# A change to a kernel

A Trainium2 kernel in raw Bass. Each change is traced through the code before it is run; then its result is given, and at the end why.

## The inputs

From the reference program:

~~~python
D_MODEL = 1024
BATCH = 1
SEQ = 256
DEPTH = 2
N_EVEN = (DEPTH + 1) // 2
N_ODD = DEPTH // 2
N_SUB = 3
RMS_EPS = 1e-6
FFN_RES = 0.5
D_FF = ((8 * D_MODEL // 3 + 127) // 128) * 128
POOL_WINDOWS = (2, 4, 8, 16)
POOL_GROUPS = len(POOL_WINDOWS)
POOL_DIM = D_MODEL // 2
POOL_GROUP_DIM = POOL_DIM // POOL_GROUPS
D_SSM = D_MODEL
SSD_HEADDIM = 64
SSD_HEADS = D_SSM // SSD_HEADDIM
SSD_GROUPS = 2
D_STATE = 128
CONV_K = 4
CONV_DIM = D_SSM + 2 * SSD_GROUPS * D_STATE
SSD_CHUNK = 128
IN_AB = POOL_DIM + D_SSM + CONV_DIM + SSD_HEADS
OUT_AB = POOL_DIM + D_SSM
MLA_HEADS = 16
QK_NOPE = 64
QK_ROPE = 32
V_DIM = 64
Q_LORA = 768
KV_LORA = 256
IN_MLA = Q_LORA + KV_LORA + QK_ROPE
ROPE_THETA = 10000.0
Q_BLOCK = 128
DEPTH_2 = 1
MEM_LEN = 256
HEAD_DIM = 64
N_HEADS = D_MODEL // HEAD_DIM
N_KV_GROUPS = 4
HEADS_PER_GROUP = N_HEADS // N_KV_GROUPS
CMP_BLOCK = 32
CMP_STRIDE = 16
SEL_BLOCK = 64
SEL_TOP_N = 16
WINDOW = 512
SEL_Q_CHUNK = 16
CONV_CH = D_MODEL
CONV_WIDTH = 31
def setup_inputs(seed=0):
    out = dict(first_inputs(seed))
    for name, value in second_inputs(seed + 1).items():
        if name != "x":
            out[name + "_2"] = value
    return out
def setup_inputs(seed=0):
    import zlib
    import numpy as np
    out = dict(_drawn_inputs(seed))
    spreads = {}
    factors = {'pool_scale': 6.117,
     'ssd_conv_b': 7.591,
     'ssd_d': 8.0,
     'ssd_norm_g': 4.305,
     'mla_q_norm_g': 8.0,
     'mla_kv_norm_g': 8.0,
     'norm_mix_g_2': 6.385,
     'conv_dw_b_2': 11.392,
     'conv_ln_g_2': 23.351,
     'conv_ln_b_2': 21.917,
     'cmp_pos_2': 3.568,
     'norm_x_g_2': 168.146,
     'norm_ffn_g_2': 11.502,
     'final_norm_g_2': 22.836}
    for name, (base, spread) in spreads.items():
        noise = np.random.default_rng([zlib.crc32(name.encode()), seed]).standard_normal(out[name].shape)
        drawn = base * np.exp(spread * noise) if base else spread * noise
        out[name] = __import__('jax').numpy.asarray(drawn.astype(out[name].dtype))
    for name, factor in factors.items():
        out[name] = (out[name] * factor).astype(out[name].dtype)
    return out
~~~

## The kernel

This version passes the check below. Parts that the changes do not touch are left out, as marked.

~~~python
from contextlib import ExitStack
import math
import numpy as np
import concourse.bass as bass
from concourse import mybir
F32 = mybir.dt.float32
F32R = mybir.dt.float32r
I32 = mybir.dt.int32
ALU = mybir.AluOpType
ACT = mybir.ActivationFunctionType
AX = mybir.AxisListType.X
P = 128
D = 1024
L = 256
QT = L // P
KT = D // P
FF = 2816
FT = FF // P
FG = FT // 2
# ... lines 20 to 32 left out
CONST = [("ident", 128), ("upper", 128), ("ssd_mask", 128), ("causal", 256), ("ones", 128), ("sel", 1),
# ... lines 34 to 43 left out
N_BLOCKS = 5 * FG * 6 + (1 + 16 + 8) + 12 + (1 + 8 + 6 + 3 + 4 + 8) + (1 + 16 + 8 + 2 + 2 + 2 + 2 + 2 + 2 + 8 + 8 + 8 + 8) \
    + (8 + 8 + 8 + 8)
BY_TILE = 368
def build(nc, a):
    n_stream = N_BLOCKS
    ctx = ExitStack()
    with ctx:
# ... lines 51 to 57 left out
            def up(self, by=1):
                self.n += by
                return by
# ... lines 61 to 84 left out
        ps = [ctx.enter_context(nc.psum_tensor(f"ps{i}", [P, 512], F32)) for i in range(8)]
# ... lines 86 to 88 left out
        def cs(name, lo=0, hi=None, rows=P):
            s, e = CST[name]
            return cst[0:rows, s + lo:(e if hi is None else s + hi)]
        def sm(name, lo=0, hi=None, rows=slice(0, P)):
            s, e = SML[name]
            return small[rows, s + lo:(e if hi is None else s + hi)]
        def ar(at, *shape, parts=slice(0, P)):
            n = int(np.prod(shape))
            assert at + n <= AW, (at, shape)
# ... lines 98 to 103 left out
        ident = cs("ident")
        V, A, T, G = Count("vector_steps"), Count("scalar_steps"), Count("tensor_steps"), Count("pool_steps")
        landed = [sem(f"block_landed{i}") for i in range(RING)]
        pair_bias = [sem(f"pair_bias_landed{i}") for i in range(3)]
        hi_done, lo_done, used = sem("block_hi_done"), sem("block_lo_done"), sem("block_used")
# ... lines 109 to 118 left out
        E, VE, TE, GE = nc.scalar, nc.vector, nc.tensor, nc.gpsimd
        blocks = {"pe": 0, "hi": 0, "lo": 0}
# ... lines 121 to 151 left out
        def _(sp):
# ... lines 153 to 156 left out
            def in_order(lo, hi):
                with sp.Fori(lo, hi) as i:
# ... lines 159 to 182 left out
        def _(pool):
            for dst, src in ((cols[:, :], a["cols"]), (cst[:, :], a["const"])):
                pool.dma_start(dst, src).then_inc(first_in.sem, first_in.up(16))
            for dst, src in ((x[:, :, :], a["x"].rearrange("(q p) d -> p q d", p=P)),
# ... lines 187 to 189 left out
                pool.dma_start(dst, src).then_inc(inputs.sem, inputs.up(16))
# ... lines 191 to 194 left out
        PRE = 4
        modp = ar(1616, MODC)
        mraw = [[ar(2128 + (2 * pair + half) * 4 * MODC, 4, MODC) for half in range(2)] for pair in range(3)]
        def mod_pair(c):
            return c % 3 if isinstance(c, int) and c < PRE else 1
        def mod_load(act, half, c, extra=0):
            if isinstance(c, int) and c < 3:
                pass
            elif isinstance(c, int) and c <= PRE:
# ... lines 204 to 210 left out
        def mod_landings(c):
            if isinstance(c, int) and c < PRE:
                return 16 * (c // 3 + 1)
            return c * 16 - 16 * (PRE - 2)
# ... lines 215 to 228 left out
        def mod_turn(pe, c, first=False):
# ... lines 230 to 232 left out
            for j in range(4):
                last = TE.matmul(ps[7][:, j:j + 1], modp[:, j * P:(j + 1) * P], cs("ones", 0, 1), start=True, stop=True)
# ... lines 235 to 248 left out
        def bias_tables():
            @block.tensor
            def _(pe):
                pe.wait_ge(V.sem, V.n)
                pe.wait_ge(G.sem, G.n)
                pe.wait_ge(inputs.sem, inputs.n)
                TE.matmul(ps[0][0:16, :], relx, oh, start=True, stop=True).then_inc(T.sem, T.up())
                for q in range(QT):
                    for n in range(N_CMP):
                        d0 = 256 + q * P - (16 * n + 31)
                        last = TE.matmul(ps[1][:, (q * 16 + n) * 16:(q * 16 + n + 1) * 16], ohd[:, d0:d0 + P],
                                         relx[0:32, :], start=True, stop=True)
                last.then_inc(T.sem, T.up())
            @block.vector
            def _(dve):
                dve.wait_ge(T.sem, T.n)
                dve.wait_ge(used, blocks["pe"])
                VE.tensor_copy(u_keep[:, :], ps[0][0:16, 0:384]).then_inc(V.sem, V.up())
                for q in range(QT):
                    VE.tensor_copy(biasc[:, q, 0:N_CMP, :],
                                     ps[1][:, q * 256:q * 256 + N_CMP * 16].rearrange("p (n h) -> p n h", h=16)).then_inc(V.sem, V.up())
        def normalize(src, dst, src_ready, landed_first=None):
            pooled = {}
            halves = (slice(0, 512), slice(512, 1024))
            for q in range(QT):
# ... lines 274 to 281 stand in the diff
                        act.wait_ge(V.sem, src_ready[q, f])
                        E.activation(dst(q)[:, fs], src(q)[:, fs], ACT.Square, scale=1.0 / 32,
                                       accum_out=st[:, 2 * q + f:2 * q + f + 1]).then_inc(A.sem, A.up())
                @block.gpsimd
                def _(pool):
                    pool.wait_ge(A.sem, A.n)
                    GE.tensor_scalar(st[:, 8 + q:9 + q], st[:, 2 * q:2 * q + 1], st[:, 2 * q + 1:2 * q + 2], EPS,
                                       ALU.add, ALU.add).then_inc(G.sem, G.up())
                    pool.wait_ge(G.sem, G.n)
                    GE.tensor_tensor(st[:, 16 + q:17 + q], st[:, 8 + q:9 + q], st[:, 60:61], ALU.pow).then_inc(G.sem, G.up())
                pooled[q] = G.n
            @block.vector
            def _(dve):
                for q in range(QT):
                    dve.wait_ge(G.sem, pooled[q])
                    for f, fs in enumerate(halves):
                        VE.tensor_scalar(dst(q)[:, fs], src(q)[:, fs], st[:, 16 + q:17 + q], None, ALU.mult).then_inc(V.sem, V.up())
                        src_ready[q, f] = V.n
        XN = AW - 2048
        first_norm = {(q, f): V.n for q in range(QT) for f in range(2)}
        for c in range(PRE):
# ... lines 303 to 327 left out
        def _(act):
            for half in range(2):
                mod_load(act, half, PRE, extra=8 * PRE)
# ... lines 331 to 333 left out
        def turn(src, n_kt, segs=None, scale=None, shift=None, kt0=0, dst=None, ready=None, done=False, mods_before=0):
            src_ready = ready or {(q, f): V.n for q in range(QT) for f in range(2)}
            if segs and segs[0] == (0, D):
                if not done:
                    normalize(src, dst, src_ready)
                src = dst
            elif segs:
                n = len(segs)
                @block.scalar
                def _(act):
                    act.wait_ge(V.sem, V.n)
                    act.wait_ge(A.sem, A.n)
                    for q in range(QT):
                        for s, (b, e) in enumerate(segs):
                            E.activation(dst(q)[:, b:e], src(q)[:, b:e], ACT.Square,
                                           accum_out=st[:, q * n + s:q * n + s + 1]).then_inc(A.sem, A.up())
                @block.vector
                def _(dve):
                    dve.wait_ge(A.sem, A.n)
                    for q in range(QT):
                        for s, (b, e) in enumerate(segs):
                            i = q * n + s
                            VE.tensor_scalar(st[:, 8 + i:9 + i], st[:, i:i + 1], 1.0 / (e - b), EPS,
                                               ALU.mult, ALU.add).then_inc(V.sem, V.up())
                @block.gpsimd
                def _(pool):
                    pool.wait_ge(V.sem, V.n)
                    GE.tensor_tensor(st[:, 16:16 + 2 * n], st[:, 8:8 + 2 * n],
                                       st[:, 60:61].to_broadcast([P, 2 * n]), ALU.pow).then_inc(G.sem, G.up())
                @block.vector
                def _(dve):
                    dve.wait_ge(G.sem, G.n)
                    for q in range(QT):
                        for s, (b, e) in enumerate(segs):
                            i = q * n + s
                            VE.tensor_scalar(dst(q)[:, b:e], src(q)[:, b:e], st[:, 16 + i:17 + i], None, ALU.mult).then_inc(V.sem, V.up())
                        for f in range(2):
                            src_ready[q, f] = V.n
                src = dst
            def pair_slot(kt):
                return (tmp if kt < 4 else act_s)[:, (kt // 2) % 2, :]
# ... lines 375 to 401 stand in the diff
                        dve.wait_ge(T.sem, turned_at[kt])
                        dve.wait_ge(A.sem, entry[1])
                        if done and kt == 0:
                            dve.wait_ge(V.sem, entry[0])
                        if scale is None:
                            VE.tensor_copy(slot, bank).then_inc(V.sem, V.up())
                        elif shift is None:
                            VE.tensor_scalar(slot, bank, scale(kt), None, ALU.mult).then_inc(V.sem, V.up())
                        else:
                            VE.tensor_scalar(slot, bank, scale(kt), shift(kt), ALU.mult, ALU.add).then_inc(V.sem, V.up())
                    emptied[kt] = V.n
                else:
                    @block.scalar
                    def _(act):
                        act.wait_ge(T.sem, turned_at[kt])
                        act.wait_ge(V.sem, entry[0])
                        if scale is None:
                            E.activation(slot, bank, ACT.Copy).then_inc(A.sem, A.up())
                        elif shift is None:
                            E.activation(slot, bank, ACT.Copy, scale=scale(kt)).then_inc(A.sem, A.up())
                        else:
                            E.activation(slot, bank, ACT.Identity, scale=scale(kt), bias=shift(kt)).then_inc(A.sem, A.up())
                    emptied[kt] = A.n
            def split_pair(kt):
                src2 = pair_slot(kt)
                hi2 = t_hi[:, kt0 + kt:kt0 + kt + 2, :].rearrange("p a b -> p (a b)")
                @block.scalar
                def _(act):
                    act.wait_ge(V.sem, emptied[kt])
                    act.wait_ge(A.sem, emptied[kt + 1])
                    E.activation(hi2, src2, ACT.Copy).then_inc(A.sem, A.up())
                hi_step[kt] = hi_step[kt + 1] = A.n
            def split_rest(kt):
                src2 = pair_slot(kt)
                hi2 = t_hi[:, kt0 + kt:kt0 + kt + 2, :].rearrange("p a b -> p (a b)")
                lo2 = t_lo[:, kt0 + kt:kt0 + kt + 2, :].rearrange("p a b -> p (a b)")
                @block.vector
                def _(dve):
# ... lines 440 to 448 stand in the diff
                if kt:
                    split_rest(kt - 2)
            split_rest(n_kt - 2)
            turned["at"] = (V.n, A.n)
            pay_splits()
        def split_T(src, kt, n):
            @block.scalar
            def _(act):
                act.wait_ge(V.sem, V.n)
                act.wait_ge(T.sem, T.n)
                act.wait_ge(used, blocks["pe"])
                E.activation(t_hi[:, kt:kt + n, :].rearrange("p a b -> p (a b)"), src, ACT.Copy).then_inc(A.sem, A.up())
            @block.vector
            def _(dve):
                dve.wait_ge(A.sem, A.n)
                VE.tensor_tensor(t_lo[:, kt:kt + n, :].rearrange("p a b -> p (a b)"), src,
                                   t_hi[:, kt:kt + n, :].rearrange("p a b -> p (a b)").bitcast(F32), ALU.subtract).then_inc(V.sem, V.up())
            for k in range(kt, kt + n):
                kt_ready[k] = (V.n, A.n)
        rows_made = [0]
        gate_diag = ar(AW - 1024, KT, P)
        def gate_start(kind):
            rows_made[0] += 1
            @block.vector
            def _(dve):
# ... lines 474 to 479 left out
                VE.tensor_tensor(gate_diag, ident.unsqueeze(1).to_broadcast([P, KT, P]),
                                 modc[:, kind[0]:kind[0] + 8].unsqueeze(2).to_broadcast([P, KT, P]),
                                 ALU.mult).then_inc(diag_made, 1)
        def gate_products(pe):
            pe.wait_ge(diag_made, rows_made[0])
            for k in range(2):
                last = TE.matmul(ps[6 + k][:, :], cs("ones"),
# ... lines 487 to 492 left out
        def triple(out, xh, xl, wh, wl, w_first, start, stop):
            for i, (xx, ww) in enumerate(((xh, wh), (xl, wh), (xh, wl))):
                lhs, rhs = (ww, xx) if w_first else (xx, ww)
                last = TE.matmul(out, lhs, rhs, start=start and i == 0, stop=stop and i == 2)
            return last
        def rows_product(n_kt, width, kt0=0, kind=None, put_off=False, chained=False, tile_of=None):
# ... lines 499 to 502 left out
            n_blk = -(-n_kt // per)
# ... lines 504 to 507 left out
            for group in groups:
                blocks["pe"] += len(group)
                @block.tensor
                def _(pe):
# ... lines 512 to 514 left out
                    for q in range(QT):
                        qs = slice(q * P, (q + 1) * P)
# ... lines 517 to 519 left out
                        for i in group:
# ... lines 521 to 523 left out
                            for j in range(min(per, n_kt - i * per)):
# ... lines 525 to 528 left out
                                for f in range(hv):
                                    ws = slice(j * width + f * 512, j * width + f * 512 + wd)
                                    last = triple(ps[q * 2 + f][:, 0:wd], t_hi[:, tile(k), qs], t_lo[:, tile(k), qs],
                                                  w_hi[:, s, ws], w_lo[:, s, ws], False, k == 0, k == n_kt - 1)
# ... lines 533 to 542 left out
                if kind is not None and group[0] == 1:
                    gate_start(kind)
                if kind is not None and group[0] == 3:
# ... lines 546 to 553 left out
        def narrow_product(n, bank):
            h = blocks["pe"]
            blocks["pe"] += 1
            s = h % RING
            fresh = turned["at"] == (V.n, A.n)
            turned["at"] = (V.n, A.n + 1) if fresh else (0, 0)
            @block.tensor
            def _(pe):
                if not fresh:
                    pe.wait_ge(V.sem, V.n)
                    pe.wait_ge(A.sem, A.n)
                pe.wait_ge(lo_done, h + 1)
                for k in range(KT):
                    if fresh:
                        pe.wait_ge(V.sem, kt_ready[k][0])
                        pe.wait_ge(A.sem, kt_ready[k][1])
                    ws = slice(k * n, (k + 1) * n)
                    last = triple(bank[0:n, 0:L], t_hi[:, k, :], t_lo[:, k, :], w_hi[:, s, ws], w_lo[:, s, ws], True,
                                  k == 0, k == KT - 1)
                last.then_inc(used, 1)
            next_split()
            @block.scalar
            def _(act):
                act.wait_ge(T.sem, T.n)
                act.wait_ge(used, blocks["pe"])
                act.wait_ge(V.sem, V.n)
                E.activation(tmp[0:n, 0, 0:L], bank[0:n, 0:L], ACT.Copy).then_inc(A.sem, A.up())
            acc_free[0] = acc_free[1] = (V.n, A.n)
# ... lines 582 to 593 left out
        def narrow_turn(n, bank):
            @block.tensor
            def _(pe):
                pe.wait_ge(A.sem, A.n)
                for q in range(QT):
                    last = TE.transpose(bank[:, q * n:(q + 1) * n], tmp[0:n, 0, q * P:(q + 1) * P], ident[0:n, 0:n])
                last.then_inc(T.sem, T.up())
        def columns_product(n_tiles, evac, chained=False):
            fresh = turned["at"] == (V.n, A.n)
            for pair in range(n_tiles // 2):
# ... lines 604 to 611 left out
                            if pair >= 2 or chained:
                                pe.wait_ge(V.sem, bank_free[pair % 2][0])
                                pe.wait_ge(A.sem, bank_free[pair % 2][1])
                            elif not fresh:
                                pe.wait_ge(V.sem, V.n)
                                pe.wait_ge(A.sem, A.n)
                        pe.wait_ge(lo_done, h + 1)
                        wv_hi = w_hi[:, s, :].rearrange("p (k c) -> p k c", c=P)
                        wv_lo = w_lo[:, s, :].rearrange("p (k c) -> p k c", c=P)
                        for k in range(KT):
                            if pair == 0 and half == 0 and fresh:
                                pe.wait_ge(V.sem, kt_ready[k][0])
                                pe.wait_ge(A.sem, kt_ready[k][1])
                            last = triple(bank[:, half * L:(half + 1) * L], t_hi[:, k, :], t_lo[:, k, :],
                                          wv_hi[:, k, :], wv_lo[:, k, :], True, k == 0, k == KT - 1)
                        last.then_inc(used, 1)
                    if half == 0:
                        next_split()
                at_v, at_a = V.n, A.n
# ... lines 631 to 645 stand in the diff
            A0, V0 = A.n, V.n
            fresh = turned["at"] == (V.n, A.n)
            def slot(j):
                return (h0 + j) % RING
            def pe_body(pe, i, first, last_body, mod):
                for t in range(2):
                    for which in range(2):
                        j = 2 * t + which
                        pe.wait_ge(lo_done, h0 + j + 1 + RING * i)
                        if which == 0 and not (first and call == 0):
                            pe.wait_ge(gated, hb + 2 * i + (t - 1))
                        wh = w_hi[:, slot(j), :].rearrange("p (k c) -> p k c", c=P)
                        wl = w_lo[:, slot(j), :].rearrange("p (k c) -> p k c", c=P)
                        for k in range(KT):
                            if first and j == 0 and fresh:
                                pe.wait_ge(V.sem, kt_ready[k][0])
                                pe.wait_ge(A.sem, kt_ready[k][1])
                            last = triple(ps[4 + t][:, which * L:(which + 1) * L], t_hi[:, k, :], t_lo[:, k, :],
                                          wh[:, k, :], wl[:, k, :], True, k == 0, k == KT - 1)
                        last.then_inc(used, 1)
                        if last_body and t == 0 and which == 0 and residual is not None:
                            gate_products(pe)
                if last_body:
                    for q in range(QT):
                        qs = slice(q * P, (q + 1) * P)
                        for t in range(2):
# ... lines 672 to 675 left out
                            for f in range(2):
                                fs = slice(f * 512, (f + 1) * 512)
                                last = triple(ps[2 * q + f][:, :], g_hi[:, t, qs], g_lo[:, t, qs],
                                              w_hi[:, slot(j), fs], w_lo[:, slot(j), fs], False, False, t == 1)
                            if q == 1:
                                last.then_inc(used, 1)
                        if q == 0:
                            last.then_inc(T.sem, T.up())
                            acc_step[0] = T.n
                            if mod is not None:
                                if residual is not None:
# ... lines 687 to 689 left out
                for t in range(2):
# ... lines 691 to 693 left out
                    for q in range(QT):
                        qs = slice(q * P, (q + 1) * P)
                        for f in range(2):
                            fs = slice(f * 512, (f + 1) * 512)
                            last = triple(ps[2 * q + f][:, :], g_hi[:, t, qs], g_lo[:, t, qs],
                                          w_hi[:, slot(j), fs], w_lo[:, slot(j), fs], False,
                                          first and t == 0, last_body and t == 1)
                    last.then_inc(used, 1)
                    if t == 0 and mod is not None:
                        mod_turn(pe, mod)
            def hi_next(act, i, j, static):
# ... lines 705 to 710 left out
                s = slot(j)
# ... lines 712 to 714 left out
            def lo_next(dve, i, j, static):
# ... lines 716 to 721 left out
                s = slot(j)
# ... lines 723 to 725 left out
            def act_body(act, i, static, mod, more):
                for t in range(2):
                    hi_next(act, i, 2 * t, static)
                    if t == 0 and static and i == FG - 1 and residual is not None:
                        gate_keep(act, residual)
# ... lines 731 to 735 left out
                    if mod is not None and more:
                        mod_load(act, t, mod + 1)
                if not (static and i == FG - 1):
                    hi_next(act, i, 4, static)
                    hi_next(act, i, 5, static)
            def dve_body(dve, i, static, mod):
                for t in range(2):
                    if mod is not None:
                        mod_products(dve, mod, range(4 * t, 4 * t + 2))
                    lo_next(dve, i, 2 * t, static)
                    if mod is not None:
# ... lines 747 to 754 left out
                late = static and i == FG - 1
                if not late:
                    lo_next(dve, i, 4, static)
                if mod is not None:
# ... lines 759 to 761 left out
            def emit(lo, hi, mod_of):
                loop = hi - lo > 1
                @block.tensor
                def _(pe):
                    if lo == 0 and not fresh:
                        pe.wait_ge(V.sem, V0)
                        pe.wait_ge(A.sem, A0)
                    if loop:
                        with pe.Fori(lo, hi) as i:
                            pe_body(pe, i, False, False, mod_of(i))
                    else:
                        pe_body(pe, lo, lo == 0, lo == FG - 1, mod_of(lo))
                @block.scalar
                def _(act):
                    if loop:
                        with act.Fori(lo, hi) as i:
                            act_body(act, i, False, mod_of(i), True)
                    else:
                        m = mod_of(lo)
                        act_body(act, lo, True, m, m is not None and lo + 1 < n_mod)
                @block.vector
                def _(dve):
                    if loop:
                        with dve.Fori(lo, hi) as i:
                            dve_body(dve, i, False, mod_of(i))
                    else:
                        dve_body(dve, lo, True, mod_of(lo))
            def with_mod(i):
                return i + mod0
            def no_mod(i):
                return None
            if n_mod:
                blocks["hi"] = h0 + RING
                emit(0, 1, with_mod)
                if n_mod == FG:
                    emit(1, FG - 1, with_mod)
                    if residual is not None:
                        gate_start(residual)
                    emit(FG - 1, FG, with_mod)
                else:
                    emit(1, n_mod - 1, with_mod)
                    emit(n_mod - 1, n_mod, with_mod)
                    for i in range(n_mod, FG):
                        if i == FG - 1 and residual is not None:
                            gate_start(residual)
                        emit(i, i + 1, no_mod)
            else:
                emit(0, 1, no_mod)
                emit(1, FG - 1, no_mod)
                if residual is not None:
                    gate_start(residual)
                emit(FG - 1, FG, no_mod)
# ... lines 814 to 819 stand in the diff
            for q in range(QT):
                @block.vector
                def _(dve):
                    if q == 0:
                        dve.wait_ge(T.sem, acc_step[0])
                        dve.wait_ge(A.sem, A.n)
                    else:
                        dve.wait_ge(T.sem, T.n)
                        dve.wait_ge(used, blocks["pe"])
                    product = (tmp if q == 0 else act_s)
                    if kind is not None:
                        dve.wait_ge(row_kept, rows_made[0])
                        for f in range(2):
                            VE.tensor_tensor(product[:, f, :], ps[2 * q + f][:, :], grow[:, f * 512:(f + 1) * 512],
                                               ALU.mult).then_inc(V.sem, V.up())
                    for f in range(2):
                        fs = slice(f * 512, (f + 1) * 512)
                        if kind is not None:
                            dve.wait_ge(V.sem, V.n - 1)
# ... lines 839 to 842 left out
        def norm_x(gain, mods=None, ready=None, mods_before=0):
            if mods is not None:
# ... lines 845 to 853 left out
                turn(lambda q: x[:, q, :], KT, [(0, D)], lambda k: sg[:, k:k + 1], lambda k: modc[:, sh + k:sh + k + 1],
                     dst=lambda q: ar(XN, QT, D)[:, q, :], ready=ready or dict(x_ready), done=ready is not None,
                     mods_before=mods_before)
            else:
                turn(lambda q: x[:, q, :], KT, [(0, D)], lambda k: gain(k, 1), None,
                     dst=lambda q: ar(XN, QT, D)[:, q, :], ready=dict(x_ready))
        def mod_at(layer, which):
            return layer * 72 + which * 8
        owed[0] = RING - 2
        norm_x(lambda k, n: col("norm_g", k, n), (mod_at(0, 0), mod_at(0, 1)), ready=first_norm, mods_before=PRE)
        ffn(0, FG, PRE, (mod_at(0, 2), 0.5))
        norm_x(lambda k, n: col("norm_g", 8 + k, n), (mod_at(0, 3), mod_at(0, 4)), mods_before=PRE + FG)
        xb = ar(0, 12, 259)
        xc = ar(3108, 12, L)
        up = ar(6180, 4, 272)
        zt = ar(7268, QT, D)
        xdt, xde = ar(0, QT, D), ar(2048, D)
        xs = ar(9316, QT, D)
        ys = ar(11364, QT, D)
        btok = ar(13412, 2, P)
        s0 = 13668
        dtr, dtm, dte, dtu, dtv, adt, acs, eacs = (ar(s0 + 32 * k, QT, 16) for k in range(8))
        flat = {id(v): ar(s0 + 32 * k, 32) for k, v in enumerate((dtr, dtm, dte, dtu, dtv, adt, acs, eacs))}
# ... lines 877 to 883 stand in the diff
            pool.wait_ge(used, blocks["pe"])
            GE.memset(xb[:, :, 0:3], 0.0).then_inc(G.sem, G.up())
            GE.memset(up[:, :, 0:16], 0.0).then_inc(G.sem, G.up())
        def step_sizes():
            narrow_turn(16, ps[7])
            @block.vector
            def _(dve):
                dve.wait_ge(T.sem, T.n)
                dve.wait_ge(used, blocks["pe"])
                for q in range(QT):
                    VE.tensor_tensor(dtr[:, q, :], ps[7][:, q * 16:(q + 1) * 16], rowv[:, 0:16], ALU.add).then_inc(V.sem, V.up())
                dve.wait_ge(V.sem, V.n)
                VE.tensor_scalar(dtu, dtr, -1.0, None, ALU.mult).then_inc(V.sem, V.up())
                VE.tensor_scalar(dtm, dtr, 0.0, None, ALU.max).then_inc(V.sem, V.up())
                dve.wait_ge(V.sem, V.n)
                VE.tensor_tensor(dtu, dtu, dtr, ALU.min).then_inc(V.sem, V.up())
            @block.scalar
            def _(act):
                act.wait_ge(V.sem, V.n)
# ... lines 903 to 992 left out
        rows_product(KT, D, chained=True, put_off=True)
# ... lines 994 to 1001 left out
        def _(pe):
            pe.wait_ge(V.sem, V.n)
            for c in range(QT):
                TE.matmul(ps[7][:, c * 16:(c + 1) * 16], cs("upper"), adt[:, c, :], start=True, stop=True)
            TE.matmul(ps[7][:, 32:48], cs("ones"), adt[:, 0, :], start=True, stop=True).then_inc(T.sem, T.up())
            for g in range(4):
                if g == 0:
                    pe.wait_ge(small_in.sem, small_in.n)
                TE.matmul(ps[4 + g // 2][:, (g % 2) * L:(g % 2 + 1) * L], sm("pool_w", g * P, (g + 1) * P),
# ... lines 1011 to 1024 left out
        for n in range(5):
# ... lines 1026 to 1029 left out
            def _(pe):
# ... lines 1031 to 1035 left out
                for k in range(tiles):
                    last = TE.transpose(bank[:, k * P:(k + 1) * P], xc[:, t0 + k, q * P:(q + 1) * P], ident)
# ... lines 1038 to 1074 left out
        def _(pe):
            pe.wait_ge(A.sem, A.n)
            for c in range(QT):
                for g in range(2):
                    last = TE.matmul(ps[6][:, (2 * c + g) * P:(2 * c + g + 1) * P], xc[:, 8 + g, c * P:(c + 1) * P],
                                     xc[:, 10 + g, c * P:(c + 1) * P], start=True, stop=True)
            pe.wait_ge(V.sem, V.n)
            for g in range(2):
                last = TE.matmul(ps[4 + g][:, :], btok[:, g, :], xde[:, g * 512:(g + 1) * 512], start=True, stop=True)
# ... lines 1084 to 1095 left out
        def sums_on_all_rows(n):
            @block.tensor
            def _(pe):
                pe.wait_ge(V.sem, less_at.get(n - 2, state_at))
                for h in range(4):
                    last = TE.matmul(ps[6 + n % 2][:, h * P:(h + 1) * P],
# ... lines 1102 to 1122 left out
        for n in range(-1, 8):
# ... lines 1124 to 1127 left out
            if n < 0:
                @block.tensor
                def _(pe):
                    for g_ in range(2):
                        last = TE.matmul(ps[4 + g_][:, :], xc[:, 10 + g_, P:2 * P], state[:, g_ * 512:(g_ + 1) * 512],
# ... lines 1133 to 1144 left out
            def _(pe):
                pe.wait_ge(V.sem, decay_at[n])
                for h in range(4):
                    hh = 4 * quad + h
                    last = TE.matmul(ps[2 * c + g][:, (hh % 8) * 64:(hh % 8 + 1) * 64],
# ... lines 1150 to 1186 left out
                                   zt[:, 1, g * 512:(g + 1) * 512], ALU.mult).then_inc(V.sem, V.up())
        turn(lambda q: ys[:, q, :], KT, [(0, 512), (512, 1024)], lambda k: col("ssd_norm", k), None,
             dst=lambda q: xs[:, q, :])
        mod_first(PRE + FG)
        between = [0]
        def left_over():
            between[0] += 1
            if between[0] in (4, 5, 6, 7):
                @block.vector
                def _(dve):
                    mod_products(dve, PRE + FG, range(2 * between[0] - 8, 2 * between[0] - 6))
            if between[0] == 9:
                @block.tensor
                def _(pe):
                    pe.wait_ge(row_kept, rows_made[0])
                    mod_turn(pe, PRE + FG)
                @block.vector
                def _(dve):
                    mod_add(dve, PRE + FG)
# ... lines 1206 to 1216 stand in the diff
            at = [0]
            for kts in spans:
                at.append(at[-1] + P * len(kts))
            width = at[-1]
            prep_done, prep_free, exp_done, sc_free, pt_done, pt_evac, out_done = {}, {}, {}, {}, {}, {}, {}
            s_used, pv_done = {}, {}
            start = (V.n, A.n)
            for step in range(n + 3):
                h = step
                if prepare is not None and h < n:
                    prepare(h, prep_done, prep_free, start)
                h = step - 1
                if 0 <= h < n:
                    bank = ps[2 + h % 2]
                    sl = act_s[:, h % 2, 0:width]
                    nm, sums = st[:, 20 + 4 * (h % 2):22 + 4 * (h % 2)], st[:, 32 + 2 * (h % 4):34 + 2 * (h % 4)]
                    @block.tensor
                    def _(pe):
                        pe.wait_ge(V.sem, sc_free.get(h - 2, start[0]))
                        pe.wait_ge(A.sem, prep_done.get(h, start[1]))
                        for q, kts in enumerate(spans):
                            steps = scores(h, q, kts)
                            for i, (lhs, rhs) in enumerate(steps):
                                last = TE.matmul(bank[:, at[q]:at[q + 1]], lhs, rhs, start=i == 0,
# ... lines 1241 to 1244 left out
                    def _(dve):
                        dve.wait_ge(T.sem, prep_free[h])
                        if bias is None:
# ... lines 1248 to 1253 left out
                        else:
                            for q, (lo, hi, b) in enumerate(bias(h)):
                                VE.tensor_tensor_reduce(out=sl[:, lo:hi], in0=bank[:, lo:hi], in1=b, scale=-scale,
# ... lines 1257 to 1260 left out
                    def _(act):
                        act.wait_ge(V.sem, V.n)
                        for q in range(QT):
                            E.activation(sl[:, at[q]:at[q + 1]], sl[:, at[q]:at[q + 1]], ACT.Exp,
                                         scale=1.0 if bias is None else -1.0,
# ... lines 1266 to 1268 left out
                if 0 <= h < n:
# ... lines 1270 to 1272 left out
                    def _(pe):
                        pe.wait_ge(A.sem, exp_done[h])
                        pe.wait_ge(A.sem, pt_evac.get(h - 2, 0))
                        for k in range(width // P):
                            last = TE.transpose(pbank[:, k * P:(k + 1) * P], sl[:, k * P:(k + 1) * P], ident)
# ... lines 1278 to 1285 left out
                if 0 <= h < n:
# ... lines 1287 to 1289 left out
                    def _(pe):
                        pe.wait_ge(A.sem, pt_evac[h])
                        pe.wait_ge(V.sem, out_done.get(h - 2, start[0]))
                        for q, kts in enumerate(spans):
                            for i, kt in enumerate(kts):
                                c = at[q] + i * P
                                last = TE.matmul(obank[:, q * dv:(q + 1) * dv], tmp[:, h % 2, c:c + P], values(h, kt),
# ... lines 1297 to 1305 left out
        norm_x(lambda k, n: col("norm_g", 32 + k, n), (mod_at(1, 3), mod_at(1, 4)))
# ... lines 1307 to 1317 left out
        narrow_product(32, ps[4])
# ... lines 1319 to 1354 left out
        def rope(dve, dst, src, q, heads, out1, out2):
# ... lines 1356 to 1358 left out
            x1, x2 = src[:, :, 0:16], src[:, :, 16:32]
# ... lines 1360 to 1367 left out
        rows_product(KT, D, put_off=True)
# ... lines 1369 to 1388 left out
        rows_product(6, D, put_off=True)
# ... lines 1390 to 1403 left out
        for part in range(2):
            rows_product(2, D, kt0=6, chained=True, put_off=True)
            def keep_kv(q):
                for f in range(2):
                    src = ps[2 * q + f][:, :].rearrange("p (h d) -> p h d", d=P)
# ... lines 1409 to 1411 left out
                    E.activation(k3[:, h0:h0 + 4, 0:64], src[:, :, 0:64], ACT.Copy).then_inc(A.sem, A.up())
                    E.activation(v3[:, h0:h0 + 4, :], src[:, :, 64:128], ACT.Copy).then_inc(A.sem, A.up())
            keep_rows(keep_kv)
        def mla_prepare(h, done, free, start):
            bank = ps[h % 2]
            @block.tensor
            def _(pe):
                pe.wait_ge(V.sem, start[0])
                pe.wait_ge(A.sem, done.get(h - 2, start[1]))
                for i, src in enumerate((qm, kf)):
                    for q in range(QT):
                        last = TE.transpose(bank[0:96, (2 * i + q) * P:(2 * i + q + 1) * P],
                                            src[:, q, h * 96:(h + 1) * 96], ident)
                last.then_inc(T.sem, T.up())
            @block.scalar
            def _(act):
# ... lines 1428 to 1431 left out
                done[h] = A.n
# ... lines 1433 to 1444 left out
        rows_product(KT, D, kind=(mod_at(1, 5), 1.0), put_off=True)
        add_residual((mod_at(1, 5), 1.0))
        norm_x(lambda k, n: col("norm_g", 40 + k, n), (mod_at(1, 6), mod_at(1, 7)))
        ffn(3, 0, 0, (mod_at(1, 8), 0.5))
# ... lines 1449 to 1478 left out
                                                  in1=grow[:, fs], op0=ALU.mult, op1=ALU.mult).then_inc(V.sem, V.up())
                        x_ready[q, f] = V.n
        norm_rows("g_first")
        norm_x(lambda k, n: col("mix", k, n))
        qT = ar(0, KT, L)
        kd = [ar(2048, 4, L), ar(3072, 4, L)]
        vd = [ar(4096, QT, L), ar(4608, QT, L)]
        gattn = ar(5120, KT, L)
        cin = ar(7168, KT, 286)
        cv = ar(9456, KT, L)
        gconv = ar(11504, KT, L)
        cmp_in = [ar(13552, 4, L), ar(14576, 4, L)]
        gates = ar(15600, QT, 48)
        TAPS = 2
        kcmp = ar(15700, 64)
        scale64 = 1.0 / math.sqrt(64.0)
        zc = ar(15764, 64)
        coef = ar(15828, QT, 16)
        cm, csum = ar(15860, QT, 16), ar(15892, QT, 16)
# ... lines 1498 to 1504 stand in the diff
            pool.wait_ge(used, blocks["pe"])
            pool.wait_ge(V.sem, V.n)
            GE.memset(cin[:, :, 0:30], 0.0).then_inc(G.sem, G.up())
            GE.memset(grow[:, :], 0.0).then_inc(G.sem, G.up())
        kcmp_at = [0]
        cin_step = {}
        cin_at = V.n
        pending = [(pair, lo, min(31, lo + TAPS)) for pair in range(KT // 2) for lo in range(0, 31, TAPS)]
        def next_taps():
            if pending and 2 * pending[0][0] + 1 in cin_step:
                taps(*pending.pop(0))
        meanwhile.append(next_taps)
        def evac_conv(pair, bank):
            s = act_s[:, pair % 2, 0:L]
            @block.scalar
            def _(act):
                act.wait_ge(T.sem, T.n)
                act.wait_ge(used, blocks["pe"])
                act.wait_ge(V.sem, cin_step.get(pair - 2, cin_at))
# ... lines 1524 to 1537 left out
        def taps(pair, lo, hi):
            @block.vector
            def _(dve):
                dve.wait_ge(G.sem, G.n)
                for k in range(lo, hi):
# ... lines 1543 to 1559 left out
        def evac_cmp_in(pair, bank):
# ... lines 1561 to 1563 left out
            def _(act):
                act.wait_ge(T.sem, T.n)
                act.wait_ge(used, blocks["pe"])
                for half in range(2):
                    src = b3[64 * half:64 * half + 64]
                    E.activation(dst[0:64, half:4:2, :], src, ACT.Copy).then_inc(A.sem, A.up())
                    E.activation(dst[64:128, half:4:2, 0:L - 1], src[:, :, 1:L], ACT.Copy).then_inc(A.sem, A.up())
# ... lines 1571 to 1599 left out
        for kind in range(2):
            src, zk = cmp_in[kind], zc_of[kind]
            @block.tensor
            def _(pe):
                pe.wait_ge(A.sem, cmp_in_at)
                for lp in range(16):
                    w = sm("w1", (kind * 16 + lp) * 64, (kind * 16 + lp + 1) * 64)
                    TE.matmul(cmp_z[kind][0:64, 0:60], w, src[:, :, 2 * lp:2 * lp + 16 * (N_CMP - 1) + 1:16],
                              start=lp == 0, stop=lp == 15)
                for lp in range(16):
                    w = sm("w1", (kind * 16 + lp) * 64, (kind * 16 + lp + 1) * 64)
                    last = TE.matmul(cmp_pos[kind][0:64, 0:1], w, sm("pos", kind * 16 + lp, kind * 16 + lp + 1),
# ... lines 1612 to 1636 left out
        def _(pe):
            for kind in range(2):
# ... lines 1639 to 1641 left out
                if kind == 0:
                    TE.matmul(cmp_o[0][0:64, 0:60], w, zk[0:64, 0:60], start=True, stop=True).then_inc(T.sem, T.up())
                else:
                    for g in range(4):
                        last = TE.matmul(cmp_o[1][0:N_CMP, g * 64:(g + 1) * 64], zk[0:64, g * N_CMP:(g + 1) * N_CMP], w,
# ... lines 1647 to 1714 left out
        def _(pe):
            pe.wait_ge(A.sem, kcmp_at[0])
            for q in range(QT):
                for h in range(HEADS):
                    b = 64 * (h % 2)
                    c = q * 256 + (h // 2) * 32
                    last = TE.matmul(ps[4 + h % 2][:, c:c + N_CMP], qT[b:b + 64, h // 2, q * P:(q + 1) * P],
# ... lines 1722 to 1773 left out
        def _(pe):
            pe.wait_ge(V.sem, probs_at)
            for q in range(QT):
                for g in range(4):
                    last = TE.transpose(ps[6 + q][:, g * P:(g + 1) * P], act_s[:, q, g * P:(g + 1) * P], ident)
# ... lines 1779 to 1795 left out
        def pass_scores(n):
# ... lines 1797 to 1799 left out
            def _(pe):
# ... lines 1801 to 1805 left out
                for q, (lo, hi) in enumerate(in_q):
                    last = TE.matmul(ps[2 + n % 2][:, lo:hi], qT[b:b + 64, pr, q * P:(q + 1) * P],
                                     kd[br][b:b + 64, h // 4, 0:hi - lo], start=True, stop=True)
# ... lines 1809 to 1812 left out
            def _(dve):
# ... lines 1814 to 1816 left out
                for q, (lo, hi) in enumerate(in_q):
                    bias = bias_of[pr % 3][:, h % 2, L - (hi - lo):L]
                    VE.tensor_tensor_reduce(out=act_s[:, n % 2, lo:hi], in0=ps[2 + n % 2][:, lo:hi], in1=bias, scale=-1.0,
# ... lines 1820 to 1824 left out
            def _(act):
                act.wait_ge(V.sem, sc_read[n])
                for q, (lo, hi) in enumerate(in_q):
                    E.activation(act_s[:, n % 2, lo:hi], act_s[:, n % 2, lo:hi], ACT.Exp, scale=-1.0,
# ... lines 1829 to 1837 left out
        def pass_scale(n):
# ... lines 1839 to 1842 left out
            def _(dve):
# ... lines 1844 to 1848 left out
                for q, (lo, hi) in enumerate(in_q):
                    VE.tensor_scalar(act_s[:, n % 2, lo:hi], act_s[:, n % 2, lo:hi], rinv[:, q:q + 1], None,
                                       ALU.mult).then_inc(V.sem, V.up())
            scaled[n] = V.n
        def pass_turn(n):
            @block.tensor
            def _(pe):
                pe.wait_ge(V.sem, scaled[n])
                pe.wait_ge(A.sem, pt_kept.get(n - 2, pc_at))
                for k in range(3):
                    last = TE.transpose(ps[4 + n % 2][:, k * P:(k + 1) * P], act_s[:, n % 2, k * P:(k + 1) * P], ident)
# ... lines 1860 to 1866 left out
        def pass_values(n):
# ... lines 1868 to 1871 left out
            def _(pe):
                if n % 4 == 0:
                    pe.wait_ge(A.sem, o_kept.get(pr - 2, pc_at))
                    TE.matmul(bank[:, 0:L], vcmp[:, g, (pr % 2) * P:(pr % 2 + 1) * P], pc_t[:, g, :], start=True, stop=False)
                pe.wait_ge(A.sem, pt_kept[n])
                for kt in (1, 0):
                    last = TE.matmul(bank[rows, kt * P:L], vd[br][:, kt, g * 64:(g + 1) * 64],
# ... lines 1879 to 1905 left out
        assert fill_at[0] == 32 and not fill_todo and not lo_todo
        while pending:
            next_taps()
        def channel_sums(src, bank):
            @block.tensor
            def _(pe):
                pe.wait_ge(V.sem, V.n)
                pe.wait_ge(A.sem, A.n)
                for k in range(KT):
                    last = TE.matmul(bank[:, 0:L], cs("ones"), src[:, k, :], start=k == 0, stop=k == KT - 1)
# ... lines 1916 to 2035 left out
        rows_product(KT, D, put_off=True, tile_of=out_tile)
# ... lines 2037 to 2049 left out
        rows_product(KT, D, put_off=True)
# ... lines 2051 to 2063 left out
        rows_product(KT, D, put_off=True)
        add_residual(None)
        norm_x(lambda k, n: col("nffn", k, n))
        ffn(4, 0, 0, None)
# ... lines 2068 to 2093 left out
def pack_stream(i):
# ... lines 2095 to 2115 left out
    assert out.shape[0] == N_BLOCKS, (out.shape, N_BLOCKS)
# ... lines 2117 to 2140 left out
def constants():
# ... lines 2142 to 2145 left out
    seen = np.zeros((P, QT, 16), bool)
# ... lines 2147 to 2150 left out
    c = {
        "ident": p == j, "upper": p <= j, "ssd_mask": np.where(p <= j, 0, NEG),
# ... lines 2153 to 2189 left out
~~~

## The check

Each version is built for the chip and then run in the instruction-level simulator with its race detector on. The run must end, and the outputs must be finite and agree with the reference within bounds. A version can fail by a data race, a semaphore race, a deadlock, NaN or inf, wrong values, a read of memory that it has not written, or a refusal by the build. The simulator fills memory that was never written with NaN and refuses most reads of bytes that still belong to an earlier tile.

## Change 1, to the kernel above

~~~diff
--- before.py
+++ after.py
@@ -274,8 +274,6 @@
                 @block.scalar
                 def _(act):
                     act.wait_ge(A.sem, A.n)
-                    act.wait_ge(T.sem, T.n)
-                    act.wait_ge(used, blocks["pe"])
                     if landed_first is not None:
                         act.wait_ge(landed_first.sem, landed_first.n)
                     for f, fs in enumerate(halves):
@@ -375,27 +373,35 @@
             entry = (V.n, A.n)
             emptied = {}
             hi_step, turned_at = {}, {}
-            def bank_of(kt):
-                return ps[4 + kt] if kt < 4 else ps[6 + kt % 2]
-            def transpose_tile(kt):
+            by_tokens = bool(segs) and segs[0] == (0, D) and not done
+            def in_bank(kt):
+                if by_tokens:
+                    place = (4, 5, 0, 1, 6, 7, 6, 7)[kt]
+                else:
+                    place = 4 + kt if kt < 4 else 6 + kt % 2
+                lo = L if by_tokens and kt >= 6 else 0
+                return ps[place][:, lo:lo + L]
+            def transpose_tile(kt, qs):
                 @block.tensor
                 def _(pe):
-                    if kt == 0:
+                    if kt == 0 and qs[0] == 0:
                         pe.wait_ge(A.sem, entry[1])
-                    if mods_before and kt == 3:
+                    if mods_before and kt == (5 if by_tokens else 3) and qs[0] == 0:
                         pe.wait_ge(mod_added, mods_before)
                     prior = kt - 2
-                    if kt >= 4 and prior % 2 == 0:
-                        pe.wait_ge(V.sem, emptied[prior])
-                    if kt >= 4 and prior % 2 == 1:
-                        pe.wait_ge(A.sem, emptied[prior])
-                    for q in range(QT):
+                    if kt >= (6 if by_tokens else 4) and qs[-1] == QT - 1:
+                        if prior % 2 == 0:
+                            pe.wait_ge(V.sem, emptied[prior])
+                        else:
+                            pe.wait_ge(A.sem, emptied[prior])
+                    for q in qs:
                         pe.wait_ge(V.sem, src_ready[q, kt // 4])
-                        last = TE.transpose(bank_of(kt)[:, q * P:(q + 1) * P], src(q)[:, kt * P:(kt + 1) * P], ident)
-                    last.then_inc(T.sem, T.up())
+                        last = TE.transpose(in_bank(kt)[:, q * P:(q + 1) * P], src(q)[:, kt * P:(kt + 1) * P], ident)
+                    if qs[-1] == QT - 1:
+                        last.then_inc(T.sem, T.up())
                 turned_at[kt] = T.n
             def empty_tile(kt):
-                bank, slot = bank_of(kt)[:, 0:L], pair_slot(kt)[:, (kt % 2) * L:(kt % 2 + 1) * L]
+                bank, slot = in_bank(kt), pair_slot(kt)[:, (kt % 2) * L:(kt % 2 + 1) * L]
                 if kt % 2 == 0:
                     @block.vector
                     def _(dve):
@@ -440,9 +446,12 @@
                     dve.wait_ge(A.sem, hi_step[kt])
                     VE.tensor_tensor(lo2, src2, hi2.bitcast(F32), ALU.subtract).then_inc(V.sem, V.up())
                 kt_ready[kt0 + kt] = kt_ready[kt0 + kt + 1] = (V.n, hi_step[kt])
+            if by_tokens:
+                for kt in range(n_kt):
+                    transpose_tile(kt, (0,))
             for kt in range(0, n_kt, 2):
-                transpose_tile(kt)
-                transpose_tile(kt + 1)
+                for k in (kt, kt + 1):
+                    transpose_tile(k, (1,) if by_tokens else (0, 1))
                 empty_tile(kt)
                 empty_tile(kt + 1)
                 split_pair(kt)
@@ -631,15 +640,16 @@
                 evac(pair, bank)
                 bank_free[pair % 2] = (V.n if V.n > at_v else 0, A.n if A.n > at_a else 0)
                 next_split()
-        def mod_first(c):
+        def mod_first(c, place_free=False):
             @block.scalar
             def _(act):
-                act.wait_ge(V.sem, V.n)
-                act.wait_ge(T.sem, T.n)
-                act.wait_ge(used, blocks["pe"])
+                if not place_free:
+                    act.wait_ge(V.sem, V.n)
+                    act.wait_ge(T.sem, T.n)
+                    act.wait_ge(used, blocks["pe"])
                 for half in range(2):
                     mod_load(act, half, c)
-        def ffn(call, n_mod, mod0, residual):
+        def ffn(call, n_mod, mod0, residual, next_mod=None):
             h0 = blocks["pe"]
             assert blocks["hi"] == h0 + RING
             hb = 2 * FG * call
@@ -814,6 +824,8 @@
             blocks["pe"] = h0 + FG * RING
             blocks["hi"] = min(n_stream, h0 + FG * RING + RING - 2)
             owed[0] = 2
+            if next_mod is not None:
+                mod_first(next_mod, place_free=True)
             add_residual(residual)
         acc_step = {}
         def add_residual(kind):
@@ -877,7 +889,7 @@
         alog, dend = ar(s0 + 256, 16), ar(s0 + 272, 16)
         decay = ar(13960, 2, 512)
         state = ar(14984, D)
-        narrow_product(16, ps[0])
+        narrow_product(16, ps[2])
         @block.gpsimd
         def _(pool):
             pool.wait_ge(T.sem, T.n)
@@ -1206,11 +1218,10 @@
         meanwhile.append(left_over)
         rows_product(12, D, kind=(mod_at(0, 5), 1.0), put_off=True)
         meanwhile.clear()
+        mod_first(PRE + FG + 1, place_free=True)
         add_residual((mod_at(0, 5), 1.0))
-        mod_first(PRE + FG + 1)
         norm_x(lambda k, n: col("norm_g", 16 + k, n), (mod_at(0, 6), mod_at(0, 7)))
-        ffn(1, FG, PRE + FG + 1, (mod_at(0, 8), 0.5))
-        mod_first(PRE + 2 * FG + 1)
+        ffn(1, FG, PRE + FG + 1, (mod_at(0, 8), 0.5), next_mod=PRE + 2 * FG + 1)
         norm_x(lambda k, n: col("norm_g", 24 + k, n), (mod_at(1, 0), mod_at(1, 1)))
         ffn(2, N_MOD - PRE - 2 * FG - 1, PRE + 2 * FG + 1, (mod_at(1, 2), 0.5))
         def attention(n, spans, dk, scores, values, dv, out, scale, bias, prepare=None, v0=0):
@@ -1498,7 +1509,7 @@
         pc_t = ar(13552, 4, L)
         bias_of = [ar(at, 2, L) for at in (14576, 15088, 15952)]
         vcmp = grow[:, :].rearrange("p (g n) -> p g n", g=4)
-        narrow_product(48, ps[0])
+        narrow_product(48, ps[2])
         @block.gpsimd
         def _(pool):
             pool.wait_ge(T.sem, T.n)
~~~

### Trace

1. Hunks in order.
- `normalize`: the ACT squares lose `T.sem`/`used` waits; they write `dst` (the XN area) and `st`.
- `turn`: `by_tokens`, `in_bank`; tiles 0..7 go to banks 4,5,0,1,6,7,6,7, with the last two at columns 256..511; per-token transposes.
- Loop: eight q=0 calls first, then q=1 calls.
- `mod_first(place_free)` drops three waits; `ffn` gains `next_mod`.
- `mod_first` is called before `add_residual` in `ffn`.
- `narrow_product` for 16 and 48 moves from `ps[0]` to `ps[2]`.
- `mod_first(PRE + FG + 1)` moves ahead of its residual; `PRE + 2*FG + 1` moves into `ffn`.

2. Squares without the PE waits. Removed: `act.wait_ge(T.sem, T.n)` and `act.wait_ge(used, ...)`. Kept: A and `act.wait_ge(V.sem, src_ready[q, f])`. In `norm_x` `src_ready` is `x_ready`, written by V at the residual. The q=0 residual waits `acc_step[0]` on T, and q=1 waits `T.n` and `used`. Which PE reads could still touch XN? `XN = AW - 2048`, so `dst(1)` is `ar(AW-1024..)`, exactly `gate_diag`, which `gate_products` reads. With a gate, V passes `dve.wait_ge(row_kept, rows_made[0])` before even the q=0 product. `row_kept` follows ACT's copy of banks 6 and 7, hence both gate matmuls. The overlap is therefore ordered.

3. The q=0 squares can now run while PE still forms q=1. PE is then reading `g_hi`, `g_lo`, `t_hi`, `t_lo`, weights and `modp`. `modp` is `ar(1616, MODC)`, low in the arena. Lines 61 to 84, where `g_hi` would be placed, are left out; no printed line puts it at XN. Earlier PE reads, such as transposes from the arena, precede the final product in the PE stream, and the Trainium skill's tensor engine page says matmuls complete in program order. `acc_step[0]` therefore covers them.

4. First norm. `first_norm` holds `V.n`, and the squares also wait for `landed_first`. `bias_tables` reads `relx`, `oh` and `ohd` on PE, but its V copies wait `T.sem`. Its call site and those placements are left out, so nothing is concluded beyond that.

5. Python bookkeeping in `turn`. The q=0 call has `qs == (0,)`, and `qs[-1] == 1` is false, so T is not raised. `turned_at[kt]` gets an early value that the q=1 call overwrites before `empty_tile(kt)` reads it. Does q=0 of tile 6 look up a missing `emptied[4]`? The lookup is under `qs[-1] == QT - 1`, so it is not reached. At q=1 for tile 6, `emptied[4]` and `emptied[5]` were set on the preceding trip.

6. First trip: PE waits `A.sem >= entry[1]` and V for `src_ready[0,0]`, and writes columns 0..127 of banks 4,5,0,1. Tiles 4..7 wait `src_ready[0,1]`. Were banks 0 and 1 still being read by `add_residual`? V reads all of banks 0..3 there before it issues the `normalize` multiplies, and `src_ready[0,0]` is the value of such a multiply. VectorE is a strict FIFO, and the increments are on those instructions. ACT readers of these banks are covered by `entry[1]`.

7. Banks 6 and 7. q=0 puts tile 4 at bank 6 columns 0..127 and tile 6 at 256..383; bank 7 holds tiles 5 and 7. q=1 of tile 4 writes 128..255, then raises T; V reads bank 6. q=1 of tile 5 touches bank 7 only. q=1 of tile 6 writes 384..511 after `pe.wait_ge(V.sem, emptied[4])`. Tile 7 does likewise after `A.sem >= emptied[5]`. V reads bank 6 for tile 6 while PE writes bank 7. No bank is read by one engine while PE writes it. On a middle trip, tiles 2 and 3 in banks 0 and 1, PE moves on to banks 6 and 7 while V reads 0 and ACT reads 1. A later transpose leaves the other half's data intact: the has_written rules clear bits, not data.

8. `mod_added`. `mod_turn` writes `ps[7]`. Bank 7 is first used by tile 5 under `by_tokens`, and the wait moved to `kt == 5`, with `qs[0] == 0`, ahead of tile 7 as well. The first norm is `done`, so it keeps 3 and bank 7. Could the wait hang? V is given its `mod_add` before the turn, and nothing of V inside the turn precedes it. For the third and fourth norms `mods_before` is 0; V's `mod_add` for PRE+FG, emitted in `left_over`, lies before the residual, and `src_ready` orders it. For the last body of `ffn(1)` the V placement is in left-out lines.

9. Products after a turn now follow reads of banks 0 and 1. A fresh product starts on `kt_ready[0] = (V after split_rest(0), hi_step[0])`. `hi_step[0]` precedes ACT's `empty_tile(3)`, which reads `ps[1]`. Can a product write `ps[1]` too early? PE has already passed `A.sem >= emptied[5]`, later than `emptied[3]` on ACT, and `V.sem >= emptied[4]`, later than `emptied[2]`. Both reads are over before any product matmul. Banks 4 and 5 are covered by the same two waits.

10. `narrow_product(16, ps[2])`. Last reader of bank 2 is the q=1 residual, before `src_ready`. The following ACT copy reads `ps[2]`, and `acc_free[0] = acc_free[1] = (V.n, A.n)` covers both accumulator pairs. Might `columns_product` use bank 2 at once? Its bank line is in 604 to 611, left out. The `ffn` columns use 4 and 5, and the MLA narrow product, followed by rows, alone takes `ps[4]`; no printed line puts columns in bank 2. This remains a residual risk.

11. `mod_first(PRE+FG+1, place_free=True)`. `mod_pair` gives 1, so `mraw[1]`. Its arena was handed over by the earlier `mod_first(PRE+FG)`, which keeps full waits. The remaining hazard is V's `mod_products(PRE+FG)` still reading `mraw[1]` as the new DMA lands. In `act_body` the same `mod_load(act, t, mod + 1)` reloads pair 1 with no printed wait around it while V multiplies chunk `mod`, and the `extra=8 * PRE` argument points to a count of products. Thus a guard would sit inside `mod_load`, at left-out lines 204 to 210. V's slices are ranges 0..7 at `between` 4..7, emitted before the load, so such a guard is met without a cycle.

12. `next_mod=PRE+2*FG+1` in `ffn(1)`. The last body has `lo + 1 < n_mod` false, so it does not load; `mod_first` supplies that chunk exactly once. `mraw[1]` is untouched by the residual, which uses `tmp`/`act_s`, and by XN at the arena's top. Landing counts are unchanged, one load per half for each chunk, in the old order. No A or V count shifts in printed code.

13. Weighing. The riskiest new access is PE writing `ps[0]`/`ps[1]` in the turn and again in the next product; `src_ready` closes the entry and `pe.wait_ge(A.sem, emptied[prior])` closes the exit. The unprinted guards in `mod_load` and the columns bank leave some chance of a race. No printed line shows one, so the forecast is a pass.

Verdict before the run: it passes the check (chance of passing: 80 in 100).

### Result

The version passed the check.

## Why change 1 passed

A near version failed with a data race:

~~~text
PsumBankConflict: PSUM bank conflict (core 0): DVE READ(ps4) and the earlier PE WRITE(ps4) both use PSUM bank 4, partitions 0-31, and nothing orders them: the earlier instruction is PE instruction #57 and engine DVE is only synchronized with PE instructions through #56.
Prior Instruction I-557 :  PE Matmult wait:S[vector_steps]>=6 out=[dt.float32@ps4_set+384:[[512, 128], [1, 128]]] in=[dt.float32@cst_set:[[913, 128], [1, 128]], dt.float32@arena_set+15568:[[16464, 128], [1, 128]]] start_tensor_calc=True stop_tensor_calc=True is_transpose=True tile_size=(128, 128) tile_position=(0, 0)  update:S[tensor_steps]++1
[cut]
~~~

From that version to this one:

~~~diff
--- before.py
+++ after.py
@@ -374,7 +374,12 @@
             emptied = {}
             hi_step, turned_at = {}, {}
-            assert n_kt == KT
+            by_tokens = bool(segs) and segs[0] == (0, D) and not done
             def in_bank(kt):
-                return ps[4 + kt // 2][:, (kt % 2) * L:(kt % 2 + 1) * L]
+                if by_tokens:
+                    place = (4, 5, 0, 1, 6, 7, 6, 7)[kt]
+                else:
+                    place = 4 + kt if kt < 4 else 6 + kt % 2
+                lo = L if by_tokens and kt >= 6 else 0
+                return ps[place][:, lo:lo + L]
             def transpose_tile(kt, qs):
                 @block.tensor
@@ -382,6 +387,12 @@
                     if kt == 0 and qs[0] == 0:
                         pe.wait_ge(A.sem, entry[1])
-                    if mods_before and kt == 6 and qs[0] == 0:
+                    if mods_before and kt == (5 if by_tokens else 3) and qs[0] == 0:
                         pe.wait_ge(mod_added, mods_before)
+                    prior = kt - 2
+                    if kt >= (6 if by_tokens else 4) and qs[-1] == QT - 1:
+                        if prior % 2 == 0:
+                            pe.wait_ge(V.sem, emptied[prior])
+                        else:
+                            pe.wait_ge(A.sem, emptied[prior])
                     for q in qs:
                         pe.wait_ge(V.sem, src_ready[q, kt // 4])
@@ -436,5 +447,4 @@
                     VE.tensor_tensor(lo2, src2, hi2.bitcast(F32), ALU.subtract).then_inc(V.sem, V.up())
                 kt_ready[kt0 + kt] = kt_ready[kt0 + kt + 1] = (V.n, hi_step[kt])
-            by_tokens = src_ready[0, 0] != src_ready[1, 0]
             if by_tokens:
                 for kt in range(n_kt):
@@ -880,5 +890,5 @@
         decay = ar(13960, 2, 512)
         state = ar(14984, D)
-        narrow_product(16, ps[0])
+        narrow_product(16, ps[2])
         @block.gpsimd
         def _(pool):
@@ -1500,5 +1510,5 @@
         bias_of = [ar(at, 2, L) for at in (14576, 15088, 15952)]
         vcmp = grow[:, :].rearrange("p (g n) -> p g n", g=4)
-        narrow_product(48, ps[0])
+        narrow_product(48, ps[2])
         @block.gpsimd
         def _(pool):
~~~

The easiest place to break is the overlap of a tile's evacuation with PE's next transpose. The skill's PSUM page forbids two engines on one bank × quadrant at once, even at disjoint columns.

The near version used `ps[4 + kt // 2]`, so tiles 0 and 1 shared bank 4. The PE write at `ps4_set+384` is column 256 + 128: tile 1, q = 1. Its source `arena_set+15568` agrees if AW is the printed row step 16464: 14416 + 1024 + 128. On PE, tile 0's evacuation waits only for `turned_at[0]`, so DVE was synchronized through #56 while #57 wrote. The DVE read is likely `empty_tile(0)`; it is not named. The operand and `vector_steps>=6` point to an early turn, likely the first norm.

Now adjacent tiles never share a bank. That first norm is `done`, so tiles 0 and 1 use banks 4 and 5; token turns use `(4, 5, 0, 1, 6, 7, 6, 7)`. Reuse by tile 6 waits V for `emptied[4]`, by tile 7 waits A for `emptied[5]`. In token turns the earlier q = 0 writes of tiles 6 and 7 precede any evacuation of tiles 4 and 5, because those need the later q = 1 transposes. Entry to banks 0 and 1 is closed by `src_ready[0, 0]`, a normalize multiply queued on V after the residual's bank reads.

On a chip. No chip run of this version is shown, and a pass in the simulator leaves that open.

The trace in hindsight. The forecast was right. Step 7 decided it: it walked banks 6 and 7 tile by tile and found V and PE always in different banks, the property the near version lacked; steps 6 and 9 closed entry and exit of banks 0 and 1. Steps 3 and 4 (placement of `g_hi` and the bias tables), 10 (the columns bank) and 11 (a guard inside `mod_load`) rested on left-out lines, 11 partly on a guess from `extra=8 * PRE`. The pass shows the checker found no race there in this program; it does not show which unseen line orders them.

To carry over. When transposes are rearranged over PSUM banks, check for each evacuation which bank PE writes next, by whole bank and not by columns, and that every reuse waits for the engine that emptied the bank.
